# A change to a kernel

A Trainium2 kernel in raw Bass. Each change is traced through the code before it is run; then its result is given, and at the end why.

## The inputs

From the reference program:

~~~python
D_MODEL = 1024
BATCH = 1
SEQ = 256
DEPTH = 1
HEAD_DIM = 64
N_HEADS = D_MODEL // HEAD_DIM
MOBA_HEADS = N_HEADS // 2
DIL_HEADS = N_HEADS - MOBA_HEADS
MOBA_WIDTH = MOBA_HEADS * HEAD_DIM
DIL_WIDTH = DIL_HEADS * HEAD_DIM
MIX_WIDTH = MOBA_WIDTH + DIL_WIDTH
IN_WIDTH = 3 * MIX_WIDTH
MOBA_BLOCK = 256
MOBA_TOPK = 3
MOBA_Q_CHUNK = 32
DIL_PAIRS = ((128, 1), (512, 4), (2048, 16))
DIL_BLOCK = 128
REL_BUCKETS = 32
REL_MAX_EXACT = 16
REL_MAX_DIST = 2048
PEER_HEADS = 8
PEER_N_KEYS = 128
PEER_N_EXPERTS = PEER_N_KEYS * PEER_N_KEYS
PEER_TOPK = 16
PEER_DK = 128
PEER_CHUNK = 128
DEEPNORM_ALPHA = (2 * DEPTH) ** 0.25
DEEPNORM_BETA = (8 * DEPTH) ** -0.25
LN_EPS = 1e-5
NEG_INF = -1e30
kernel_name = "hybrid_moba_dilated_peer_block"
_drawn_inputs = setup_inputs
def setup_inputs(seed: int = 0) -> dict:
    key = jax.random.key(seed)
    ks = jax.random.split(key, 17)
    f32 = jnp.float32
    def nrm(k, shape, s):
        return jax.random.normal(k, shape, f32) * s
    beta = DEEPNORM_BETA
    col_scale = jnp.concatenate([
        jnp.ones((2 * MOBA_WIDTH,), f32), jnp.full((MOBA_WIDTH,), beta, f32),
        jnp.ones((2 * DIL_WIDTH,), f32), jnp.full((DIL_WIDTH,), beta, f32)])
    return {
        "x": nrm(ks[0], (BATCH, SEQ, D_MODEL), 1.0),
        "c": nrm(ks[1], (BATCH, D_MODEL), 1.0),
        "w_ada": nrm(ks[2], (DEPTH, D_MODEL, 6 * D_MODEL), 0.2 * D_MODEL ** -0.5),
        "b_ada": nrm(ks[3], (DEPTH, 6 * D_MODEL), 0.01),
        "w_in": nrm(ks[4], (DEPTH, D_MODEL, IN_WIDTH), D_MODEL ** -0.5) * col_scale,
        "rel_bias": nrm(ks[5], (N_HEADS, REL_BUCKETS), 0.2),
        "gn_moba": 1.0 + nrm(ks[6], (DEPTH, MOBA_WIDTH), 0.02),
        "gn_dil": 1.0 + nrm(ks[7], (DEPTH, DIL_WIDTH), 0.02),
        "w_out": nrm(ks[8], (DEPTH, MIX_WIDTH, D_MODEL), beta * MIX_WIDTH ** -0.5),
        "ln1_g": 1.0 + nrm(ks[9], (DEPTH, D_MODEL), 0.02),
        "ln1_b": nrm(ks[10], (DEPTH, D_MODEL), 0.02),
        "w_q_peer": nrm(ks[11], (DEPTH, D_MODEL, PEER_HEADS * PEER_DK), D_MODEL ** -0.5),
        "sub_keys": nrm(ks[12], (DEPTH, 2, PEER_N_KEYS, PEER_DK // 2), (PEER_DK // 2) ** -0.5),
        "peer_u": nrm(ks[13], (DEPTH, PEER_N_EXPERTS, D_MODEL), beta * D_MODEL ** -0.5),
        "peer_v": nrm(ks[14], (DEPTH, PEER_N_EXPERTS, D_MODEL), beta),
        "ln2_g": 1.0 + nrm(ks[15], (DEPTH, D_MODEL), 0.02),
        "ln2_b": nrm(ks[16], (DEPTH, D_MODEL), 0.02),
    }
def setup_inputs(seed=0):
    import zlib
    import numpy as np
    out = dict(_drawn_inputs(seed))
    spreads = {}
    factors = {'gn_moba': 11.416, 'gn_dil': 12.071, 'ln2_g': 8.351, 'ln2_b': 8.225}
    for name, (base, spread) in spreads.items():
        noise = np.random.default_rng([zlib.crc32(name.encode()), seed]).standard_normal(out[name].shape)
        drawn = base * np.exp(spread * noise) if base else spread * noise
        out[name] = __import__('jax').numpy.asarray(drawn.astype(out[name].dtype))
    for name, factor in factors.items():
        out[name] = (out[name] * factor).astype(out[name].dtype)
    return out
~~~

## The kernel

This version passes the check below. Parts that the changes do not touch are left out, as marked.

~~~python
import math
from contextlib import ExitStack
import numpy as np
import concourse.bass as bass
from concourse import mybir
F32 = mybir.dt.float32
I32 = mybir.dt.int32
U32 = mybir.dt.uint32
ALU = mybir.AluOpType
ACT = mybir.ActivationFunctionType
AX = mybir.AxisListType
P = 128
D = 1024
T = 256
NT = T // P
KC = D // P
HD = 64
NH = 16
CH = 512
BUCKETS = 32
ROW = 384
# ... lines 22 to 27 left out
TOPK = 16
SLOTS = PH * TOPK
PAIR = 2 * TOPK
TURNS = SLOTS // PAIR
RING = 8
WRING = 4
TAKEN = -3e38
# ... lines 35 to 84 stand in the diff
    out = [("dot", i)]
    if i < len(HEAD1):
        out += [("piece", 1, j) for j in HEAD1[i]]
    head, j = divmod(i - TOPK // 2, TOPK)
    if head >= 0 and head + 2 < NT * PH and j < PIECES:
        out += [("piece", head + 2, j)]
    out += BESIDE.get(i, [])
    if i >= SLOTS:
        out += {SLOTS + 3: [("ln2a", 0)], SLOTS + 7: [("ln2b", 0)], SLOTS + 10: [("ln2c", 0, n) for n in range(2)]}.get(i, [])
    if i == FOLD:
        out += [("fold",)]
    return out + ([("slot", i - LAG)] if i >= LAG else [])
PLAN += [step for i in range(NT * SLOTS) for step in gather_steps(i)]
PLAN += [("slot", NT * SLOTS - LAG + i) for i in range(LAG)]
# ... lines 99 to 107 stand in the diff
RING_ROUND = [RING_AT[:i].count(r) for i, r in enumerate(RING_AT)]
RING_BEFORE = [max((j for j in range(i) if RING_AT[j] == r), default=None) for i, r in enumerate(RING_AT)]
PE_SLOTS = [i for i in range(NT * SLOTS) if i not in BY_DVE]
def unit_heads(u):
    t, g, par, half = UNITS[u]
    b0, n = (0, 4) if t == 0 else (2 * half, 2)
    return b0, n, 8 * g + 4 * par + b0
class Steps:
    def __init__(self, eng, sem):
        self.eng, self.sem, self.n = eng, sem, 0
    def then(self, ins):
        ins.then_inc(self.sem, 1)
        self.n = self.n + 1
    def settle(self):
        self.eng.wait_ge(self.sem, self.n)
def build(nc, A, out):
    ctx = ExitStack()
    with ctx:
        def sb(name, shape, dt=F32):
            return ctx.enter_context(nc.sbuf_tensor(name, shape, dt))
        def sem(name):
            return ctx.enter_context(nc.semaphore(name))
# ... lines 130 to 132 left out
        xT = xT_y[:].rearrange("p (k t) -> p k t", k=KC)
        y = xT_y[:].rearrange("p (t c) -> p t c", t=NT)
        hT_yT = sb("hT_yT", [P, KC * T])
        hT = hT_yT[:].rearrange("p (k t) -> p k t", k=KC)
        x = sb("x", [P, NT, D])
        QT_h2T = sb("QT_h2T", [P, KC * T])
        QT = QT_h2T[:].rearrange("p (b t) -> p b t", b=KC)
# ... lines 140 to 143 left out
        V_x1 = sb("V_x1", [P, NT, D])
# ... lines 145 to 147 left out
        toep = T_h2[:].rearrange("p (h k) -> p h k", h=NH)
        h2_0 = sb("h2_0", [P, D])
        yT = [part.rearrange("p (k c) -> p k c", k=KC) for part in (h2_0[:], hT_yT[:, 0:D])]
        h2 = (h2_0[:], T_h2[:, 0:D])
        mod = sb("mod", [P, 4, D])
        lnw = sb("lnw", [P, 4, D])
        diag = sb("diag", [P, DIAGS, P])
        places = [wring[:, n] for n in range(WRING)] + [tile[:].rearrange("p r (k n) -> p (r k) n", n=CH) for tile in (lnw,)]
        places += [H_s[:].rearrange("p (k n) -> p k n", n=CH)]
        ln1 = H_s[:, NT * D:].rearrange("p (r c) -> p r c", r=2)
        patches = [H_s[:, 0:2 * D].rearrange("p (k n) -> p k n", n=CH), xT_y[:, D:2 * D].rearrange("p (k n) -> p k n", n=CH), V_x1[:, 1:2, 0:CH],
                   diag[:].rearrange("p (r i) c -> p r (i c)", r=1)]
        patch_of = [(i, k) for i, patch in enumerate(patches) for k in range(patch.shape[1])]
# ... lines 161 to 167 stand in the diff
        probT = probs[:, 2 * CH:].rearrange("p (u k) -> p u k", u=2)
        halves["low"] = (probs[:], xT_y[:])
        onehot = probT[0:BUCKETS, 0, 0:ROW]
        maskrow = probT[0:NH, 1, 0:ROW]
        biasrow = prob[0:NH, 0, 0:ROW]
        relT = sb("relT", [BUCKETS, NH])
        consts = sb("consts", [P, P + TOPK])
        ident, iota = consts[:, 0:P], consts[:, P:P + TOPK]
        ones = sb("ones", [P, P])
        cin = sb("cin", [P, KC])
        ctanh = sb("ctanh", [P, KC])
        cact = sb("cact", [P, KC])
        badac = sb("badac", [P, 2 * KC])
        modc = sb("modc", [P, 2 * KC])
# ... lines 182 to 204 left out
        e_all = sb("e_all", [P, NT * SLOTS], I32)
        g_all = sb("g_all", [P, NT * SLOTS])
        pre = sb("pre", [P, PAIR])
        gel = sb("gel", [P, PAIR])
        weight = sb("weight", [P, PAIR])
        bank = [ctx.enter_context(nc.psum_tensor(f"bank{i}", [P, CH], F32))[:] for i in range(8)]
# ... lines 211 to 224 stand in the diff
        sq_ready = sem("sq_ready")
        mean_ready, std_ready = sem("mean_ready"), sem("std_ready")
        inverse_ready, h2_ready, rows2_ready = sem("inverse_ready"), sem("h2_ready"), sem("rows2_ready")
        set_ready = sem("set_ready")
        dve_step, act_step = sem("dve_step"), sem("act_step")
        best_ready, bexp_ready, e_ready, g_ready = sem("best_ready"), sem("bexp_ready"), sem("e_ready"), sem("g_ready")
        slot_in = [sem(f"slot_in{i}") for i in range(RING)]
        slot_done, half_done, dve_slot_done, weight_ready = sem("slot_done"), sem("half_done"), sem("dve_slot_done"), sem("weight_ready")
        dots_ready, diag_ready = sem("dots_ready"), sem("diag_ready")
        f_taken, out_ready, out_done = sem("f_taken"), sem("out_ready"), sem("out_done")
        def tile_sum(t):
            return (bank[STEP_BANKS:], bank[:2])[t]
        def spent(eng, i):
            if i in BY_DVE:
                eng.wait_ge(dve_slot_done, BY_DVE.index(i) + 1)
            else:
                eng.wait_ge(slot_done, PE_SLOTS.index(i) + 1)
        def filled(eng, step):
            b, n = PLACE[step]
            eng.wait_ge(bank_full[b], n + 1)
            return bank[b]
        def freed(step):
            return bank_free[PLACE[step][0]]
        def settle_bank(eng, step):
# ... lines 249 to 255 stand in the diff
            arrived(eng, n, 1)
            return places[W_PLACES[n]]
        def query_weights(eng, t, i):
            if t == 0 and i < 2:
                return lambda k, w=chunk(eng, ("q", 0)): w[:, k, :]
            part = "low" if i < 2 else "high"
            eng.wait_ge(wq_in[part], 32)
            w = [half.rearrange("p (k n) -> p k n", n=CH) for half in halves[part]]
            return lambda k: w[k // (KC // 2)][:, k % (KC // 2), :]
# ... lines 265 to 271 stand in the diff
            sp.dma_start(cin[:], A["c"]).then_inc(c_in, 16)
            def load(key, halves=(0, 1)):
                n = CHUNK[key]
                src = A["w"][n].rearrange("p (k n) -> p k n", k=KC)
# ... lines 276 to 299 stand in the diff
            load(("in", 4))
            filled(sp, ("qk", 1, 1))
            load(("ada", 6))
            summed(sp, 4)
# ... lines 304 to 314 stand in the diff
            load(("ada", 10))
            filled(sp, ("qk", 3, 1))
# ... lines 317 to 329 stand in the diff
            sp.wait_ge(rows2_ready, 1)
            load_half("high", 1)
            settle_bank(sp, ("S", 7))
            load_half("high", 0)
            filled(sp, ("PV", len(UNITS) - 1))
            load_half("low", 0)
            for g in range(2):
                filled(sp, ("wo", 1, g, 1))
            sp.dma_start(lnw[0:1].rearrange("p r c -> p (r c)"), A["ln"]).then_inc(lnw_in, 16)
            filled(sp, ("yT", 1, 0))
            filled(sp, ("yT", 1, 1))
            sp.wait_ge(sq_ready, 2)
            filled(sp, ("q", 0, 3))
            load_half("low", 1)
            for t in range(NT):
                for n in range(2):
                    half = slice(CH * n, CH * n + CH)
                    sp.wait_ge(out_ready, 2 * t + n + 1)
                    sp.dma_start(out[0, P * t:P * t + P, half], V_x1[:, t, half]).then_inc(out_done, 16)
            sp.wait_ge(out_done, 16 * 2 * NT)
        @block.tensor
        def _(pe):
            def open_bank(step):
                b, n = PLACE[step]
                if n:
                    pe.wait_ge(bank_free[b], n)
                return bank[b], bank_full[b]
            def product(dst, lhs, rhs, n=KC):
                for k in range(n):
                    last = nc.tensor.matmul(dst, lhs(k), rhs(k), start=(k == 0), stop=(k == n - 1))
                return last
            def slot(i):
                t, s = divmod(i, SLOTS)
                m = PE_SLOTS.index(i)
                pe.wait_ge(diag_ready, m + 1)
                for n in range(2):
                    last = nc.tensor.matmul(tile_sum(t)[n], diag[:, m % DIAGS, :],
                                            ring[:, RING_AT[i], D + CH * n:D + CH * n + CH],
                                            start=(s == 0), stop=(s == SLOTS - 1))
# ... lines 369 to 389 stand in the diff
            for step in PLAN:
                kind = step[0]
                if kind == "fold":
                    pe.wait_ge(dve_slot_done, len(BY_DVE))
                    for n in range(2):
                        nc.tensor.matmul(tile_sum(0)[n], ident, dve_sum[:, CH * n:CH * n + CH], start=False, stop=False)
# ... lines 396 to 442 stand in the diff
                    product(dst[:], lambda k: hT[:, k, P * t:P * t + P], lambda k: w[:, k, :]).then_inc(full, 1)
                elif kind == "lnb":
                    r, n = step[1:]
                    pe.wait_ge(lnw_in, 16)
                    nc.tensor.matmul(dst[:], ones[0:1, :], lnw[0:1, r, CH * n:CH * n + CH], start=True, stop=True).then_inc(full, 1)
                elif kind == "modrow":
                    pe.wait_ge(set_ready, 1)
                    pe.wait_ge(acc_ready, step[1] + 5)
                    nc.tensor.matmul(dst[:], ones[:], acc[:, step[1] % 4, :], start=True, stop=True).then_inc(full, 1)
                elif kind == "S":
                    t, g, par, half = UNITS[step[1]]
                    b0, n, _ = unit_heads(step[1])
# ... lines 455 to 459 left out
                    for j in range(n):
                        last = nc.tensor.matmul(dst[:, keys * j:keys * j + keys], QT[r, 4 * g + b0 + j, P * t:P * t + P],
                                                KT[r, 4 * g + b0 + j, 0:keys], start=True, stop=True)
                    last.then_inc(full, 1)
                elif kind == "Tr":
                    pe.wait_ge(exp_ready, step[1] + 1)
                    pe.wait_ge(consts_in, 32)
                    for j in range(4):
                        last = nc.tensor.transpose(dst[:, P * j:P * j + P], prob[:, step[1] % 2, P * j:P * j + P], ident)
                    last.then_inc(full, 1)
                elif kind == "PV":
                    t, g, par, half = UNITS[step[1]]
                    b0, n, _ = unit_heads(step[1])
# ... lines 473 to 475 left out
                    for j in range(n):
                        c = D // 2 * g + P * (b0 + j) + HD * par
                        for kt in range(t + 1):
                            at = P * ((t + 1) * j + kt)
                            last = nc.tensor.matmul(dst[:, HD * j:HD * j + HD], probT[:, step[1] % 2, at:at + P],
                                                    V_x1[:, kt, c:c + HD], start=(kt == 0), stop=(kt == t))
                    last.then_inc(full, 1)
                elif kind == "yT":
# ... lines 484 to 487 left out
                    for j in range(4):
                        last = nc.tensor.transpose(dst[:, P * j:P * j + P], y[:, t, P * (4 * g + j):P * (4 * g + j) + P], ident)
# ... lines 490 to 495 left out
                elif kind == "hT":
                    t, i = step[1:]
                    pe.wait_ge(h2_ready, t + 1)
                    for j in range(4):
                        last = nc.tensor.transpose(dst[:, P * j:P * j + P], h2[t][:, P * (4 * i + j):P * (4 * i + j) + P], ident)
# ... lines 501 to 512 left out
                elif kind == "s":
# ... lines 514 to 517 left out
                    for j in range(2):
                        last = nc.tensor.matmul(dst[:, P * j:P * j + P], query_T(t, i)[r, j, :], skT[r, :], start=True, stop=True)
                    last.then_inc(full, 1)
        @block.scalar
        def _(act):
# ... lines 523 to 540 left out
            def weigh(i):
# ... lines 542 to 547 left out
                ins = nc.scalar.mul(weight[:, r:r + 1], gel[:, r:r + 1], g_all[:, i:i + 1])
                if i in BY_DVE:
                    ins.then_inc(weight_ready, 1)
# ... lines 551 to 560 left out
            def evacuate(step, dst, src):
                nc.scalar.copy(dst, src).then_inc(freed(step), 1)
            def deviation(i, z):
# ... lines 564 to 568 left out
                nc.scalar.activation(lnst[:, i, 4:5], lnst[:, i, 3:4], ACT.Sqrt, bias=epsc[:], scale=1.0 / D).then_inc(std_ready, 1)
            for step in PLAN:
                kind = step[0]
                if kind == "madd":
                    m = step[1]
                    src = filled(act, ("modrow", m))
                    part = mod[:, m // 2, CH * (m % 2):CH * (m % 2) + CH]
                    if m // 2 == SH2:
                        evacuate(("modrow", m), part, src[:])
                    else:
                        nc.scalar.activation(part, src[:], ACT.Identity, bias=ones[:, 0:1]).then_inc(freed(("modrow", m)), 1)
                elif kind == "qk":
# ... lines 581 to 591 stand in the diff
                    keys = P * (t + 1)
                    act.wait_ge(negmax_ready, step[1] + 1)
                    for j in range(n):
                        part = prob[:, step[1] % 2, keys * j:keys * j + keys]
                        last = nc.scalar.activation(part, part, ACT.Exp, bias=negmax[:, step[1], j:j + 1],
                                                    accum_out=psum_p[:, step[1], j:j + 1])
                    last.then_inc(exp_ready, 1)
                elif kind == "Tr":
                    if step[1] >= 2:
                        b, n = PLACE[("PV", step[1] - 2)]
                        act.wait_ge(bank_full[b], n + 1)
                    evacuate(step, probT[:, step[1] % 2, :], filled(act, step)[:])
                elif kind == "ny":
# ... lines 605 to 613 left out
                    nc.scalar.activation(ystat[:, t, 1, :], ystat[:, t, 0, :], ACT.Sqrt, bias=epsc[:],
                                         scale=1.0 / CH).then_inc(sq_ready, 1)
# ... lines 616 to 627 left out
                elif kind == "s":
                    t, i, z = step[1:]
                    act.wait_ge(patch_read, 1)
# ... lines 631 to 641 left out
        def _(dve):
# ... lines 643 to 650 left out
            def add_residual(i, gate, f, res, z):
                halves = [slice(CH * n, CH * n + CH) for n in range(2)]
                own.settle()
                for n in range(2):
                    src, ready, taken = f[n]
# ... lines 656 to 663 left out
            def gate(t, g, n):
                half = slice(CH * n, CH * n + CH)
                src = filled(dve, ("wo", t, g, n))
# ... lines 667 to 680 left out
            def dot(i):
                r = RING_AT[i]
                dve.wait_ge(slot_in[r], 16 * (RING_ROUND[i] + 1))
                nc.vector.tensor_tensor_reduce(ring[:, r, 0:D], ring[:, r, 0:D], h2[i // SLOTS], 1.0, 0.0,
                                               ALU.mult, ALU.add, pre[:, i % PAIR:i % PAIR + 1]).then_inc(dots_ready, 1)
            def add_slot(i):
# ... lines 687 to 689 left out
                if m == 0:
                    filled(dve, ("v", 0, 1))
                    ins = nc.vector.tensor_scalar(dve_sum, values, weight[:, r:r + 1], None, ALU.mult)
                else:
                    dve.wait_ge(dve_slot_done, m)
                    ins = nc.vector.scalar_tensor_tensor(dve_sum, values, weight[:, r:r + 1], dve_sum, ALU.mult, ALU.add)
                ins.then_inc(dve_slot_done, 1)
            def route(head, piece):
# ... lines 698 to 701 left out
                here = slice(TOPK * head, TOPK * head + TOPK)
                own.settle()
                if piece == 0:
                    dve.wait_ge(consts_in, 32)
                    for z in range(2):
                        settle_bank(dve, ("s", t, h // 2, z))
                    for z in range(2):
                        own.then(nc.vector.max(v16[:, z, 0:8], both[:, z, :]))
                elif piece == 1:
                    for z in range(2):
                        own.then(nc.vector.match_replace(swork[:, z, :], v16[:, z, 0:8], both[:, z, :], TAKEN))
                    own.then(nc.vector.max_index(i16[:, 0, 0:8], v16[:, 0, 0:8], both[:, 0, :]))
                elif piece == 2:
                    for z in range(2):
# ... lines 716 to 721 stand in the diff
                    own.then(nc.vector.max_index(i16[:, 0, 8:16], v16[:, 0, 8:16], swork[:, 0, :]))
                elif piece == 4:
                    own.then(nc.vector.max(best[:, 0:8], cand[:, 0, :]))
                    own.then(nc.vector.max_index(i16[:, 1, 8:16], v16[:, 1, 8:16], swork[:, 1, :]))
                elif piece == 5:
                    own.then(nc.vector.match_replace(cand[:, 1, :], best[:, 0:8], cand[:, 0, :], TAKEN))
# ... lines 728 to 745 left out
                else:
                    nc.vector.scalar_tensor_tensor(e_all[:, here], eij[:, 0, :], float(NK), eij[:, 1, :],
                                                   ALU.mult, ALU.add).then_inc(e_ready, 1)
                    dve.wait_ge(bexp_ready, head + 1)
                    own.then(nc.vector.reciprocal(bsum[:, 1:2], bsum[:, 0:1]))
                    own.settle()
                    nc.vector.tensor_scalar(g_all[:, here], bexp[:], bsum[:, 1:2], None, ALU.mult).then_inc(g_ready, 1)
            for step in PLAN:
                kind = step[0]
                if kind == "bias":
                    dve.wait_ge(bias_in, 48)
                    src = filled(dve, step)
# ... lines 758 to 808 stand in the diff
                    b0, n, j0 = unit_heads(u)
                    keys = P * (t + 1)
# ... lines 811 to 817 stand in the diff
                    view = prob[:, u % 2, :].rearrange("p (j k) -> p j k", j=n)
                    nc.vector.scalar_tensor_tensor(view, src[:].rearrange("p (j k) -> p j k", j=n), SCALE,
                                                   toep[:, j0:j0 + n, 0:keys][:, :, ::-1], ALU.mult, ALU.add).then_inc(freed(step), 1)
                    settle_bank(dve, step)
                    nc.vector.tensor_reduce(negmax[:, u, 0:n], view, AX.X, ALU.max, negate=True).then_inc(negmax_ready, 1)
                elif kind == "PV":
                    u = step[1]
                    t, g, par, half = UNITS[u]
                    b0, n, _ = unit_heads(u)
# ... lines 827 to 829 left out
                    src = filled(dve, step)
                    dst = y[:, t, :].rearrange("p (g b z c) -> p g b z c", g=2, z=2, c=HD)[:, g, b0:b0 + n, par, :]
                    nc.vector.tensor_tensor(dst, src[:, 0:HD * n].rearrange("p (j c) -> p j c", j=n),
                                            prec[:, u, 0:n].unsqueeze(2).broadcast_to([P, n, HD]), ALU.mult).then_inc(freed(step), 1)
                elif kind == "xa":
                    t = step[1]
                    dve.wait_ge(x_in, 16)
# ... lines 837 to 846 left out
                elif kind == "rows2":
                    dve.wait_ge(ln1_in, 16)
# ... lines 849 to 854 left out
                    nc.vector.tensor_tensor(mod[:, SH2, :], mod[:, SH2, :], ln1[:, 1, :], ALU.add).then_inc(rows2_ready, 1)
                elif kind == "yT":
                    t, g = step[1:]
                    dve.wait_ge(gnsk_in, 32)
                    src = filled(dve, step)
# ... lines 860 to 964 left out
    feeds, A = {}, {}
# ... lines 966 to 968 left out
        A[name] = nc.dram_tensor(f"in_{name}", v.shape, mybir.dt.from_np(v.dtype), kind="ExternalInput").ap()
    A["scratch"] = nc.dram_tensor("scratch", (NH, ROW), F32, kind="Internal").ap()
# ... lines 971 to 974 left out
~~~

## The check

Each version is built for the chip and then run in the instruction-level simulator with its race detector on. The run must end, and the outputs must be finite and agree with the reference within bounds. A version can fail by a data race, a semaphore race, a deadlock, NaN or inf, wrong values, a read of memory that it has not written, or a refusal by the build. The simulator fills memory that was never written with NaN and refuses most reads of bytes that still belong to an earlier tile.

## Change 1, to the kernel above

~~~diff
--- before.py
+++ after.py
@@ -35,50 +35,52 @@
 DIAGS = 4
 PIECES = 12
 EXP_PIECE = 7
-STREAM = [("ada", 0), ("ada", 2), ("in", 0), ("ada", 1), ("ada", 3), ("in", 1), ("ada", 4), ("in", 2), ("in", 3), ("ada", 5),
+STREAM = [("ada", 0), ("in", 0), ("ada", 1), ("in", 1), ("ada", 2), ("ada", 3), ("in", 2), ("in", 3), ("ada", 4), ("ada", 5),
           ("in", 4), ("ada", 6), ("ada", 7), ("ada", 8), ("ada", 9), ("in", 5), ("out", 0), ("ada", 10), ("out", 1), ("q", 0),
           ("ada", 11), ("q", 1)]
+QUARTERS = 4
 LN_PLACE, H_PLACE = 4, 5
-W_PLACES = [0, 1, LN_PLACE, 2, 3, H_PLACE, 1, 0, 2, 3, LN_PLACE, H_PLACE, 1, 3, H_PLACE, 2, 1, 3, LN_PLACE, 3]
+W_PLACES = [0, LN_PLACE, 1, H_PLACE, 2, 3, 0, 2, 1, 3, LN_PLACE, H_PLACE, 1, 3, H_PLACE, 2, 1, 3, LN_PLACE, 3]
 W_ROUND = [W_PLACES[:n].count(place) for n, place in enumerate(W_PLACES)]
-W_ORDER = [0, 2, 1, 3, 4, 5, 6, 7, 8, 9, 10, 11]
-BY_PE = {2: (3, 7)}
+W_FIRST = [2, 2, 2, 2, 0, 0]
 NARROW = [4, 5, 6, 7, 0, 1]
 WIDE = [2, 3] + NARROW
-WIDE_FROM = 44
+WIDE_FROM = 36
 G1, SH2, SC2, G2 = range(4)
 UNITS = [(0, 0, 0, 0), (0, 0, 1, 0), (0, 1, 0, 0), (0, 1, 1, 0), (1, 1, 0, 0), (1, 1, 0, 1), (1, 1, 1, 0), (1, 1, 1, 1),
          (1, 0, 0, 0), (1, 0, 0, 1), (1, 0, 1, 0), (1, 0, 1, 1)]
 FIRST = (0, 1)
+AFTER_HEAD0 = [("piece", 1, j) for j in range(6)] + [("S", 5), ("PV", 4), ("v", 0, 1), ("gelu",)]
 PLAN = (
-    [("qkz", 0, 0), ("qkz", 0, 1), ("qkz", 1, 0), ("wsum", 0), ("bias",), ("qkz", 1, 1), ("modz", 0), ("warm", 2), ("modk", 2, 3), ("modp", 0), ("warm", 1),
-     ("modk", 2, 7), ("warm", 1), ("wsum", 2), ("modc", 0), ("qkh", 0, 0), ("qkh", 0, 1), ("wsum", 1), ("modp", 1),
-     ("qkh", 1, 0), ("wsum", 3), ("modc", 1), ("qkh", 1, 1), ("qk", 0, 0), ("qk", 0, 1), ("qk", 1, 0), ("qk", 1, 1), ("wsum", 4),
-     ("S", 0), ("S", 1), ("v", 0, 0), ("wsum", 5), ("qk", 2, 0), ("Tr", 0), ("Tr", 1), ("modrow", 0), ("madd", 0), ("PV", 0), ("PV", 1),
-     ("wsum", 6), ("qk", 2, 1), ("modrow", 1), ("madd", 1), ("wsum", 7), ("yT", 0, 0), ("qk", 3, 0), ("modrow", 2), ("madd", 2), ("wsum", 8),
-     ("modrow", 3), ("madd", 3), ("qk", 3, 1), ("wsum", 9), ("S", 2), ("S", 3), ("modrow", 4), ("madd", 4), ("v", 1, 0), ("wsum", 10),
-     ("modrow", 5), ("madd", 5), ("Tr", 2), ("Tr", 3), ("wo", 0, 0, 0), ("PV", 2), ("PV", 3), ("ny", 0),
-     ("wo", 0, 0, 1), ("yT", 0, 1), ("modrow", 6), ("xa", 0), ("wo", 0, 1, 0), ("wo", 0, 1, 1), ("rows2",), ("madd", 6), ("ln1a", 0),
-     ("v", 1, 1), ("ln1b", 0), ("wsum", 11), ("hT", 0, 0), ("hT", 0, 1), ("S", 4), ("q", 0, 0),
-     ("s", 0, 0, 0), ("s", 0, 0, 1), ("Tr", 4), ("modrow", 7)]
+    [("qkz", c, i) for c in range(2) for i in range(2)] + [("wsum", 0), ("bias",), ("warm",), ("modc", 0)]
+    + [step for h in range(QUARTERS - 1) for step in (
+        ("wsum", h + 1), ("qkh", h, 0, 0), ("qkh", h, 0, 1), ("qkh", h, 1, 0), ("modc", h + 1), ("qkh", h, 1, 1))]
+    + [("qk", 0, 0), ("qk", 0, 1), ("qk", 1, 0), ("qk", 1, 1),
+       ("S", 0), ("S", 1), ("v", 0, 0), ("wsum", 4), ("wsum", 5), ("qk", 2, 0), ("Tr", 0), ("Tr", 1), ("modrow", 0), ("madd", 0), ("PV", 0), ("PV", 1),
+       ("wsum", 6), ("qk", 2, 1), ("modrow", 1), ("madd", 1), ("yT", 0, 0), ("wsum", 7), ("qk", 3, 0), ("modrow", 2), ("madd", 2), ("wsum", 8),
+       ("modrow", 3), ("madd", 3), ("qk", 3, 1), ("wsum", 9), ("S", 2), ("S", 3), ("modrow", 4), ("madd", 4), ("v", 1, 0), ("wsum", 10),
+       ("modrow", 5), ("madd", 5), ("Tr", 2), ("Tr", 3), ("wo", 0, 0, 0), ("PV", 2), ("PV", 3), ("ny", 0),
+       ("wo", 0, 0, 1), ("yT", 0, 1), ("xa", 0), ("wo", 0, 1, 0), ("wo", 0, 1, 1), ("rows2",), ("ln1a", 0),
+       ("v", 1, 1), ("ln1b", 0), ("wsum", 11), ("hT", 0, 0), ("hT", 0, 1), ("S", 4), ("q", 0, 0), ("wsumb", 11),
+       ("s", 0, 0, 0), ("s", 0, 0, 1), ("modrow", 6), ("Tr", 4), ("madd", 6), ("modrow", 7)]
     + [("piece", 0, j) for j in range(EXP_PIECE + 1)]
     + [("q", 0, 1), ("s", 0, 1, 0), ("s", 0, 1, 1)]
     + [("piece", 0, j) for j in range(EXP_PIECE + 1, PIECES)]
-    + [("madd", 7), ("S", 5), ("PV", 4), ("v", 0, 1), ("gelu",)]
+    + [("madd", 7)] + AFTER_HEAD0
 )
-HEAD1 = [(0,), (1, 2), (3,), (4, 5), (6,), (7,), (8,), (9, 10), (11,)]
+HEAD1 = [(6,), (7,), (8,), (9,), (10,), (11,)]
 LAG = 2
-BY_DVE = [i for i in range(16, 112) if i % 16 in (2, 4, 5, 12)]
+BY_DVE = [i for i in range(16, 112) if i % 16 in (2, 4, 5)]
 FOLD = 114
 BESIDE = {
-    1: [("vcopy", 0, 1)], 5: [("Tr", 5)], 7: [("PV", 5)],
-    8: [("S", 6), ("S", 7)], 10: [("Tr", 6), ("Tr", 7)], 12: [("PV", 6), ("PV", 7)], 13: [("yT", 1, 1)],
-    14: [("S", 8), ("S", 9)], 16: [("Tr", 8), ("Tr", 9)], 18: [("PV", 8), ("PV", 9)],
-    20: [("S", 10), ("S", 11)], 22: [("Tr", 10), ("Tr", 11)], 24: [("PV", 10), ("PV", 11)], 25: [("ny", 1)], 26: [("yT", 1, 0)],
-    27: [("q", 0, 2)], 29: [("s", 0, 2, 0)], 30: [("s", 0, 2, 1)], 31: [("wo", 1, 1, 1)], 33: [("wo", 1, 1, 0)], 34: [("xa", 1)],
-    36: [("wo", 1, 0, 1)], 38: [("wo", 1, 0, 0)], 39: [("ln1a", 1)], 41: [("ln1b", 1)], 44: [("hT", 1, 0)], 45: [("hT", 1, 1)],
-    52: [("q", 0, 3)], 54: [("s", 0, 3, 0)], 55: [("s", 0, 3, 1)], 62: [("q", 1, 2)], 68: [("q", 1, 3)], 74: [("q", 1, 0)], 80: [("q", 1, 1)],
-    116: [("x1", 0)], 119: [("x1", 1)],
+    0: [("Tr", 5)], 2: [("PV", 5)],
+    3: [("S", 6), ("S", 7)], 5: [("Tr", 6), ("Tr", 7)], 7: [("PV", 6), ("PV", 7)], 9: [("S", 8), ("S", 9), ("yT", 1, 1)],
+    11: [("Tr", 8), ("Tr", 9)], 13: [("PV", 8), ("PV", 9)],
+    15: [("S", 10), ("S", 11)], 17: [("Tr", 10), ("Tr", 11)], 19: [("PV", 10), ("PV", 11)], 20: [("ny", 1)], 21: [("yT", 1, 0)],
+    22: [("wo", 1, 1, 1)], 24: [("wo", 1, 1, 0)], 25: [("xa", 1)], 26: [("wo", 1, 0, 1)], 28: [("wo", 1, 0, 0)], 29: [("ln1a", 1)],
+    31: [("ln1b", 1)], 32: [("q", 0, 2)], 34: [("s", 0, 2, 0)], 35: [("s", 0, 2, 1)], 37: [("hT", 1, 0)], 38: [("hT", 1, 1)],
+    44: [("q", 0, 3)], 46: [("s", 0, 3, 0)], 47: [("s", 0, 3, 1)], 52: [("q", 1, 2)], 116: [("x1", 0)], 119: [("x1", 1)],
+    60: [("q", 1, 3)], 68: [("q", 1, 0)], 76: [("q", 1, 1)],
 } | {84 + 2 * i + z: [("s", 1, i, z)] for i in range(4) for z in range(2)} | {96 + 2 * j: [("lnb", j // 2, j % 2)] for j in range(8)}
 def gather_steps(i):
     turn, s = divmod(i, TOPK)
@@ -99,9 +101,9 @@
 PLAN += [("ln2a", 1), ("ln2b", 1), ("ln2c", 1, 0), ("ln2c", 1, 1)]
 CHUNK = {key: n for n, key in enumerate(STREAM)}
 STEP_BANKS = 6
-NO_FILL = ("qkz", "qkh", "modz", "modp", "modk", "warm", "vcopy", "gelu", "ny", "xa", "rows2", "ln1a", "ln1b", "x1", "piece", "madd", "wsum", "dot", "slot", "fold", "ln2a", "ln2b", "ln2c")
+NO_FILL = ("qkz", "qkh", "warm", "wsumb", "gelu", "ny", "xa", "rows2", "ln1a", "ln1b", "x1", "piece", "madd", "wsum", "dot", "slot", "fold", "ln2a", "ln2b", "ln2c")
 FILLS = [s for s in PLAN if s[0] not in NO_FILL]
-APART = [("bias",), ("modc", 0)] + [("wo", 0, 1, n) for n in range(2)]
+APART = [("bias",)] + [("modc", h) for h in range(QUARTERS)] + [("wo", 0, 1, n) for n in range(2)]
 PLACE = {s: (n % STEP_BANKS, n // STEP_BANKS) for n, s in enumerate(s for s in FILLS if s not in APART)}
 PLACE |= {s: (STEP_BANKS + n % 2, n // 2) for n, s in enumerate(APART)}
 RING_AT = [(NARROW[i % len(NARROW)] if i < WIDE_FROM else WIDE[(i - WIDE_FROM) % RING]) for i in range(NT * SLOTS)]
@@ -161,7 +163,7 @@
         halves = {"high": (T_h2[:, NT * D:], H_s[:, NT * D:])}
         acc = sb("acc", [P, 4, CH])
         dve_sum = hT_yT[:, D:2 * D]
-        nought = acc[0:1, 3, :]
+        nought = acc[:, 3, :]
         probs = sb("probs", [P, 4 * CH])
         qT_first = [acc[:, 1 - i, 0:2 * P].rearrange("p (h c) -> p h c", h=2) for i in range(2)]
         prob = probs[:, 0:2 * CH].rearrange("p (u k) -> p u k", u=2)
@@ -211,14 +213,17 @@
         bank_full = [sem(f"bank_full{i}") for i in range(len(bank))]
         bank_free = [sem(f"bank_free{i}") for i in range(len(bank))]
         w_in = [[sem(f"w_in{i}_{z}") for z in range(2)] for i in range(len(places))]
-        c_in, badac_in, bias_in, xT_in, consts_in, x_in, rows_in, ln1_in, gnsk_in = (sem(n) for n in (
-            "c_in", "badac_in", "bias_in", "xT_in", "consts_in", "x_in", "rows_in", "ln1_in", "gnsk_in"))
+        c_in, badac_in, bias_in, consts_in, x_in, rows_in, ln1_in, gnsk_in = (sem(n) for n in (
+            "c_in", "badac_in", "bias_in", "consts_in", "x_in", "rows_in", "ln1_in", "gnsk_in"))
         lnw_in = sem("lnw_in")
+        xT_in = [sem(f"xT_in{i}") for i in range(2)]
+        first_in = [sem(f"first_in{i}") for i in range(QUARTERS)]
+        quarter_in = [[sem(f"quarter_in{c}_{h}") for h in range(QUARTERS)] for c in range(2)]
         rows_zero = sem("rows_zero")
         patch_read = sem("patch_read")
         patch_in = [sem(f"patch_in{i}") for i in range(len(patches))]
         wq_in = {"high": sem("wq_high_in"), "low": sem("wq_low_in")}
-        biasrow_out, hankel_in = sem("biasrow_out"), sem("hankel_in")
+        biasrow_out, hankel_in = sem("biasrow_out"), [sem(f"hankel_in{g}") for g in range(2)]
         tanh_ready, cact_ready, hT_ready = sem("tanh_ready"), sem("cact_ready"), sem("hT_ready")
         acc_ready = sem("acc_ready")
         negmax_ready, exp_ready = sem("negmax_ready"), sem("exp_ready")
@@ -249,7 +254,7 @@
             b, n = PLACE[step]
             eng.wait_ge(bank_free[b], n + 1)
         def arrived(eng, n, z):
-            eng.wait_ge(w_in[W_PLACES[n]][z], 16 * (W_ROUND[n] + 1))
+            eng.wait_ge(w_in[W_PLACES[n]][z], 16 * (W_ROUND[n] + W_FIRST[W_PLACES[n]]))
         def chunk(eng, key):
             n = CHUNK[key]
             arrived(eng, n, 0)
@@ -265,7 +270,7 @@
         def query_T(t, i):
             return qT_first[i] if t == 0 and i < 2 else qT[:, t, 2 * i:2 * i + 2]
         def summed(eng, c):
-            eng.wait_ge(acc_ready, W_ORDER.index(c) + 1)
+            eng.wait_ge(acc_ready, c + 1)
         block = ctx.enter_context(nc.Block())
         @block.sync
         def _(sp):
@@ -276,24 +281,47 @@
                 for z in halves:
                     half = slice(KC // 2 * z, KC // 2 * (z + 1))
                     sp.dma_start(places[W_PLACES[n]][:, half], src[:, half]).then_inc(w_in[W_PLACES[n]][z], 16)
-            load(("ada", 0))
-            load(("ada", 2))
-            sp.dma_start(xT, A["xT"].rearrange("p (k t) -> p k t", k=KC)).then_inc(xT_in, 16)
-            load(("in", 0), (0,))
-            load(("ada", 1))
-            load(("ada", 3))
-            load(("in", 1), (0,))
-            load(("in", 0), (1,))
-            load(("in", 1), (1,))
+            def load_modulation(h):
+                dst = places[W_PLACES[CHUNK[("ada", h)]]]
+                pieces = range(0, KC, 2) if h == 0 else range(0, KC, 4)
+                for k in pieces:
+                    rows = slice(k, k + pieces.step)
+                    done = first_in[k // 2] if h == 0 else w_in[W_PLACES[CHUNK[("ada", h)]]][k // 4]
+                    for part in range(2):
+                        src = A["w"][CHUNK[("ada", 2 * part + h // 2)]].rearrange("p (k n) -> p k n", k=KC)
+                        here, there = slice(T * part, T * part + T), slice(T * (h % 2), T * (h % 2) + T)
+                        sp.dma_start(dst[:, rows, here], src[:, rows, there]).then_inc(done, 16)
+            def load_quarter(c, h):
+                n = CHUNK[("in", c)]
+                rows = slice(2 * h, 2 * h + 2)
+                src = A["w"][n].rearrange("p (k n) -> p k n", k=KC)
+                sp.dma_start(places[W_PLACES[n]][:, rows], src[:, rows]).then_inc(quarter_in[c][h], 16)
+            def load_bias(g):
+                shifts = bass.AP(A["scratch"].tensor, 1 + NH // 2 * g * ROW, [[1, P], [ROW, NH // 2], [1, T]])
+                sp.dma_start(toep[:, NH // 2 * g:NH // 2 * (g + 1)], shifts).then_inc(hankel_in[g], 16)
+            xT_src = A["xT"].rearrange("p (k t) -> p k t", k=KC)
+            load_modulation(0)
+            sp.dma_start(xT[:, 0:2], xT_src[:, 0:2]).then_inc(xT_in[0], 16)
+            load_quarter(0, 0)
+            load_modulation(1)
+            load_quarter(1, 0)
+            sp.dma_start(xT[:, 2:KC], xT_src[:, 2:KC]).then_inc(xT_in[1], 16)
+            load_quarter(0, 1)
+            load_modulation(2)
+            load_quarter(1, 1)
+            load_quarter(0, 2)
+            load_modulation(3)
+            load_quarter(1, 2)
+            load_quarter(0, 3)
+            load_quarter(1, 3)
             sp.wait_ge(biasrow_out, 16)
-            shifts = bass.AP(A["scratch"].tensor, 1, [[1, P], [ROW, NH], [1, T]])
-            sp.dma_start(toep, shifts).then_inc(hankel_in, 16)
-            filled(sp, ("modc", 0))
-            load(("ada", 4))
+            load_bias(0)
             summed(sp, 0)
             load(("in", 2))
-            summed(sp, 1)
+            summed(sp, 2)
             load(("in", 3))
+            load(("ada", 4))
+            load_bias(1)
             summed(sp, 3)
             load(("ada", 5))
             filled(sp, ("qk", 0, 1))
@@ -304,11 +332,11 @@
             load(("ada", 7))
             summed(sp, 5)
             load(("ada", 8))
-            sp.dma_start(x[:], A["x"].rearrange("(t p) c -> p t c", p=P)).then_inc(x_in, 16)
             summed(sp, 6)
             load(("ada", 9))
             filled(sp, ("qk", 2, 1))
             load(("in", 5))
+            sp.dma_start(x[:], A["x"].rearrange("(t p) c -> p t c", p=P)).then_inc(x_in, 16)
             summed(sp, 7)
             load(("out", 0))
             summed(sp, 8)
@@ -317,13 +345,13 @@
             load(("out", 1))
             summed(sp, 9)
             sp.wait_ge(hT_ready, KC)
+            sp.dma_start(ln1.rearrange("p r c -> p (r c)"), A["ln"][:, 0:2 * D].broadcast_to([P, 2 * D])).then_inc(ln1_in, 16)
+            summed(sp, 10)
+            load(("q", 0))
             last = A["w"][CHUNK[("ada", 11)]].rearrange("p (k n) -> p k n", k=KC)
             for i, patch in enumerate(patches):
                 n = patch_of.index((i, 0))
                 sp.dma_start(patch, last[:, n:n + patch.shape[1]]).then_inc(patch_in[i], 16)
-            sp.dma_start(ln1.rearrange("p r c -> p (r c)"), A["ln"][:, 0:2 * D].broadcast_to([P, 2 * D])).then_inc(ln1_in, 16)
-            summed(sp, 10)
-            load(("q", 0))
             def load_half(part, z):
                 n = CHUNK[("q", 1 if part == "high" else 0)]
                 sp.dma_start(halves[part][z], A["w"][n, :, 2 * D * z:2 * D * z + 2 * D]).then_inc(wq_in[part], 16)
@@ -369,21 +397,19 @@
                     if s == SLOTS - 1 and n == 0:
                         last.then_inc(half_done, 1)
                 last.then_inc(slot_done, 1)
-            def column_sums(dst, c, opened):
-                summed(pe, c)
-                for j in range(4):
-                    last = nc.tensor.matmul(dst[:, 4 * c + j:4 * c + j + 1], acc[:, c, P * j:P * j + P], ones[:, 0:1],
-                                            start=not opened, stop=not opened or (c == 2 and j == 3))
-                return last
-            def projection(dst, c, i, parts):
+            def projection(dst, c, i, quarters):
                 n = CHUNK[("in", (0, 1, 3, 4)[c])]
                 w = places[W_PLACES[n]]
+                per = KC // QUARTERS
                 for j in range(2):
-                    for k in range(KC // 2 * parts[0], KC // 2 * (parts[-1] + 1)):
-                        if i == 0 and j == 0 and k % (KC // 2) == 0:
-                            arrived(pe, n, 2 * k // KC)
-                        if c == 0 and i == 0 and j == 0:
-                            pe.wait_ge(hT_ready, k + 1)
+                    for k in range(per * quarters[0], per * (quarters[-1] + 1)):
+                        if i == 0 and j == 0:
+                            if c < 2 and k % per == 0:
+                                pe.wait_ge(quarter_in[c][k // per], 16)
+                            if c >= 2 and k % (KC // 2) == 0:
+                                arrived(pe, n, 2 * k // KC)
+                            if c == 0:
+                                pe.wait_ge(hT_ready, k + 1)
                         last = nc.tensor.matmul(dst[:, T * j:T * j + T], w[:, k, P * (2 * i + j):P * (2 * i + j) + P],
                                                 hT[:, k, :], start=(k == 0 and c >= 2), stop=(k == KC - 1 and (j == 1 or c >= 2)))
                 return last
@@ -396,47 +422,34 @@
                 if kind == "slot" and step[1] not in BY_DVE:
                     i = step[1]
                     if i == 0:
-                        for step_apart in APART:
+                        for step_apart in APART[-2:]:
                             settle_bank(pe, step_apart)
                     if i == SLOTS:
                         for b in range(2):
                             pe.wait_ge(bank_free[b], sum(1 for place in PLACE.values() if place[0] == b))
                     slot(i)
-                if kind == "modp":
-                    pe.wait_ge(set_ready, 1)
-                    dst = bank[PLACE[("modc", 0)][0]] if step[1] == 0 else open_bank(("modc", 1))[0]
-                    column_sums(dst, step[1], step[1] == 0)
-                if kind == "modz":
-                    nc.tensor.matmul(open_bank(("modc", 0))[0][:, 0:2 * KC], nought[:, 0:P], nought[:, 0:2 * KC], start=True, stop=False)
-                if kind == "warm":
-                    w = places[W_PLACES[CHUNK[("ada", 0)]]]
-                    arrived(pe, CHUNK[("ada", 0)], 0)
-                    for _ in range(step[1]):
-                        nc.tensor.matmul(bank[STEP_BANKS - 1][:, 0:T], ones[:], w[:, 0, 0:T], start=True, stop=True)
-                if kind == "modk":
-                    c, k = step[1:]
-                    n = CHUNK[("ada", c)]
-                    arrived(pe, n, 2 * k // KC)
-                    pe.wait_ge(cact_ready, 1)
-                    for j in range(4):
-                        nc.tensor.matmul(bank[PLACE[("modc", 0)][0]][:, 4 * c + j:4 * c + j + 1], places[W_PLACES[n]][:, k, P * j:P * j + P],
-                                         cact[:, k:k + 1], start=False, stop=False)
                 if kind == "qkz":
                     pe.wait_ge(set_ready, 1)
-                    nc.tensor.matmul(open_bank(("qk",) + step[1:])[0], nought[:, 0:P], nought, start=True, stop=False)
+                    nc.tensor.matmul(open_bank(("qk",) + step[1:])[0], ones[:], nought, start=True, stop=False)
+                if kind == "warm":
+                    nc.tensor.matmul(bank[PLACE[("modc", 0)][0]], ones[:], nought, start=True, stop=True)
                 if kind == "qkh":
-                    projection(bank[PLACE[("qk",) + step[1:]][0]], *step[1:], (0,))
+                    h, c, i = step[1:]
+                    projection(bank[PLACE[("qk", c, i)][0]], c, i, (h,))
                 if kind in NO_FILL:
                     continue
-                dst, full = open_bank(step) if kind != "modc" and (kind != "qk" or step[1] >= 2) else (bank[PLACE[step][0]], bank_full[PLACE[step][0]])
+                dst, full = open_bank(step) if kind != "qk" or step[1] >= 2 else (bank[PLACE[step][0]], bank_full[PLACE[step][0]])
                 if kind == "bias":
                     pe.wait_ge(bias_in, 48)
                     nc.tensor.matmul(dst[0:NH, 0:ROW], relT[:], onehot, start=True, stop=True).then_inc(full, 1)
                 elif kind == "modc":
-                    column_sums(dst, 2 + step[1], step[1] == 0).then_inc(full, 1)
+                    summed(pe, step[1])
+                    for j in range(4):
+                        last = nc.tensor.matmul(dst[:, j:j + 1], acc[:, step[1], P * j:P * j + P], ones[:, 0:1], start=True, stop=True)
+                    last.then_inc(full, 1)
                 elif kind == "qk":
                     c, i = step[1:]
-                    projection(dst, c, i, (1,) if c < 2 else (0, 1)).then_inc(full, 1)
+                    projection(dst, c, i, range(QUARTERS)[-1:] if c < 2 else range(QUARTERS)).then_inc(full, 1)
                 elif kind == "v":
                     g, t = step[1:]
                     w = chunk(pe, ("in", 2 + 3 * g))
@@ -581,11 +594,11 @@
                     c, i = step[1:]
                     dst = (QT, KT)[c % 2][:, 4 * (c // 2) + 2 * i:4 * (c // 2) + 2 * i + 2, :]
                     evacuate(step, dst, filled(act, step)[:].rearrange("p (j t) -> p j t", j=2))
-                elif (kind == "v" and step[1:] != (0, 1)) or kind == "vcopy":
+                elif kind == "v":
                     g, t = step[1:]
                     if t == 1 and g == 0:
                         summed(act, 11)
-                    evacuate(("v", g, t), V_x1[:, t, CH * g:CH * g + CH], filled(act, ("v", g, t))[:])
+                    evacuate(step, V_x1[:, t, CH * g:CH * g + CH], filled(act, step)[:])
                 elif kind == "S":
                     t = UNITS[step[1]][0]
                     _, n, _ = unit_heads(step[1])
@@ -716,6 +729,8 @@
                         own.then(nc.vector.max(v16[:, z, 8:16], swork[:, z, :]))
                     own.then(nc.vector.max_index(i16[:, 1, 0:8], v16[:, 1, 0:8], both[:, 1, :]))
                 elif piece == 3:
+                    if head == 0:
+                        filled(dve, ("modrow", 6))
                     own.then(nc.vector.tensor_tensor(cand[:, 0, :].rearrange("p (i j) -> p i j", i=TOPK),
                                                      v16[:, 0, :].unsqueeze(2).broadcast_to(square),
                                                      v16[:, 1, :].unsqueeze(1).broadcast_to(square), ALU.add))
@@ -758,51 +773,58 @@
                     nc.vector.tensor_tensor(biasrow[:, ::-1], src[0:NH, 0:ROW], maskrow, ALU.add).then_inc(freed(step), 1)
                 elif kind == "modc":
                     h = step[1]
-                    dve.wait_ge(badac_in, 16)
-                    src = filled(dve, step)
-                    here = [tile.rearrange("p (s h k) -> p s h k", s=2, h=2)[:, :, h, :] for tile in (modc[:], src[:, 0:2 * KC], badac[:])]
-                    nc.vector.tensor_tensor(*here, ALU.add).then_inc(freed(step), 1)
+                    per = KC // QUARTERS
+                    if h == 0:
+                        dve.wait_ge(badac_in, 16)
+                        own.then(nc.vector.tensor_scalar(badac[:, KC:], badac[:, KC:], 1.0, None, ALU.add))
+                        own.settle()
+                    src = filled(dve, step)[:, 0:2 * per].rearrange("p (s k) -> p s k", s=2)
+                    here = [tile[:].rearrange("p (s k) -> p s k", s=2)[:, :, per * h:per * h + per] for tile in (modc, badac)]
+                    nc.vector.tensor_tensor(here[0], src, here[1], ALU.add).then_inc(freed(step), 1)
                     settle_bank(dve, step)
-                    own.then(nc.vector.tensor_scalar(here[0][:, 1], here[0][:, 1], 1.0, None, ALU.add))
-                    own.settle()
-                    dve.wait_ge(xT_in, 16)
-                    for k in range(KC // 2 * h, KC // 2 * (h + 1)):
+                    dve.wait_ge(xT_in[min(h, 1)], 16)
+                    for k in range(per * h, per * (h + 1)):
                         nc.vector.tensor_scalar(hT[:, k, :], xT[:, k, :], modc[:, KC + k:KC + k + 1], modc[:, k:k + 1],
                                                 ALU.mult, ALU.add).then_inc(hT_ready, 1)
-                elif kind == "wsum":
+                elif kind in ("wsum", "wsumb"):
                     c = step[1]
                     n = CHUNK[("ada", c)]
                     patched = c == 11
-                    if patched:
-                        dve.wait_ge(patch_in[0], 16)
-                    else:
-                        w = places[W_PLACES[n]]
-                        arrived(dve, n, 0)
-                    if c >= 4:
-                        filled(dve, ("modc", c % 2) if c < 8 else ("modrow", c - 8))
-                    dve.wait_ge(cact_ready, 1)
                     part = acc[:, c % 4, :]
-                    first = patches[0][:, 0, :] if patched else w[:, 0, :]
-                    if c < 4:
-                        own.then(nc.vector.tensor_scalar(part, first, cact[:, 0:1], None, ALU.mult))
-                    else:
-                        dve.wait_ge(rows_in, 16)
-                        row = mod[:, (c - 4) // 2, CH * (c % 2):CH * (c % 2) + CH]
-                        own.then(nc.vector.scalar_tensor_tensor(part, first, cact[:, 0:1], row, ALU.mult, ALU.add))
-                    ks = [k for k in range(1, KC) if k not in BY_PE.get(c, ())]
+                    ks = range(KC // 2) if step == ("wsum", 11) else range(KC // 2, KC) if kind == "wsumb" else range(KC)
+                    if kind == "wsum":
+                        if c >= 4:
+                            filled(dve, ("modc", c % 4) if c < 8 else ("modrow", c - 8))
+                        dve.wait_ge(cact_ready, 1)
                     for k in ks:
-                        if patched and patch_of[k][1] == 0:
-                            dve.wait_ge(patch_in[patch_of[k][0]], 16)
-                        if not patched and k == KC // 2:
-                            arrived(dve, n, 1)
+                        if patched:
+                            i, r = patch_of[k]
+                            row = patches[i][:, r, :]
+                            if r == 0:
+                                dve.wait_ge(patch_in[i], 16)
+                        else:
+                            row = places[W_PLACES[n]][:, k, :]
+                            if c == 0 and k % 2 == 0:
+                                dve.wait_ge(first_in[k // 2], 32)
+                            if c > 0 and k % (KC // 2) == 0:
+                                arrived(dve, n, 2 * k // KC)
+                        if k == 0 and c < 4:
+                            own.then(nc.vector.tensor_scalar(part, row, cact[:, 0:1], None, ALU.mult))
+                            continue
+                        if k == 0:
+                            dve.wait_ge(rows_in, 16)
+                            before = mod[:, (c - 4) // 2, CH * (c % 2):CH * (c % 2) + CH]
+                        else:
+                            own.settle()
+                            before = part
+                        ins = nc.vector.scalar_tensor_tensor(part, row, cact[:, k:k + 1], before, ALU.mult, ALU.add)
+                        if k == KC - 1:
+                            ins.then_inc(acc_ready, 1)
+                        else:
+                            own.then(ins)
+                    if step == ("wsum", 11):
                         own.settle()
-                        if patched and patch_of[k] == (1, 0):
-                            dve.sem_inc(patch_read, 1)
-                        row = patches[patch_of[k][0]][:, patch_of[k][1], :] if patched else w[:, k, :]
-                        ins = nc.vector.scalar_tensor_tensor(part, row, cact[:, k:k + 1], part, ALU.mult, ALU.add)
-                        if k != ks[-1]:
-                            own.then(ins)
-                    ins.then_inc(acc_ready, 1)
+                        dve.sem_inc(patch_read, 1)
                 elif kind == "S":
                     u = step[1]
                     t, g, par, half = UNITS[u]
@@ -811,7 +833,8 @@
                     src = filled(dve, step)
                     if u == 0:
                         dve.wait_ge(biasrow_out, 16)
-                        dve.wait_ge(hankel_in, 16)
+                    if t == 0 and par == 0:
+                        dve.wait_ge(hankel_in[g], 16)
                     if u >= 2:
                         b, m = PLACE[("Tr", u - 2)]
                         dve.wait_ge(bank_full[b], m + 1)
~~~

### Trace

1. Hunks in order.
- Schedule constants: `STREAM` and `W_PLACES` are reordered; `W_FIRST`, `QUARTERS` and `AFTER_HEAD0` are new; `W_ORDER` and `BY_PE` go; `PLAN`, `HEAD1`, `BY_DVE` and `BESIDE` change.
- `NO_FILL` and `APART`: four `modc` steps now sit in the two apart banks.
- `nought` becomes `acc[:, 3, :]`, all 128 partitions.
- Semaphores: `xT_in` and `hankel_in` become pairs; `first_in` (4) and `quarter_in` (2x4) are new.
- `arrived`: the threshold becomes `16 * (W_ROUND[n] + W_FIRST[W_PLACES[n]])`.
- `summed`: `c + 1`.
- Sync queue: `load_modulation`, `load_quarter` and `load_bias`; later loads are reordered.
- TensorE: `projection` runs by quarters; `qkz`, `warm` and `modc` are new forms.
- ScalarE: `vcopy` goes.
- VectorE: a wait in piece 3, `modc` by quarter, `wsum`/`wsumb`, and the split `hankel_in` wait.

2. Places by hand. `STREAM` numbers ada0=0, in0=1, ada1=2, in1=3, ada2=4, ada3=5, in2=6, in3=7, ada4=8, ada5=9, in4=10, ada6=11. `W_PLACES` begins 0, 4, 1, 5, 2, 3, 0, 2, 1, 3, 4, 5. So ada0 and in2 share place 0; ada1 and ada4 place 1; ada2 and in3 place 2; ada3 and ada5 place 3; in0 and in4 place 4; in1 and ada6 place 5. These six pairs need their counts checked against the new `arrived`.

3. Are the banks of the new `modc` steps sound? `APART` is bias, modc0..3, wo, wo: banks 6,7,6,7,6,7,6 with rounds 0,0,1,1,2,2,3. `open_bank` waits `bank_free[b]` >= round. modc1 in bank 6 needs the bias free, modc2 in bank 7 needs modc0 free. Each VectorE read increments `freed(step)`, so the chain closes. `warm` writes bank 7 before modc0 opens it on the same engine, and TensorE matmuls complete in program order. `APART[-2:]` waits for the last user of each bank, which covers the earlier ones.

4. Can `wsum` 3 overwrite `nought` while TensorE reads it? On VectorE, `wsum` 3 follows `modc` 0, which did `filled(dve, step)`. That count comes from a TensorE matmul behind the four `qkz` and the `warm`, so those reads are over. Who zeroes the enlarged `nought` is in lines left out; the `set_ready` wait before the first read is printed.

5. Early counts. `load_modulation(0)`: `pieces = range(0, 8, 2)`, so k=0,2,4,6; each sends two DMAs of 16 to `first_in[k // 2]`, total 32. `wsum` 0 waits `first_in[k // 2]` >= 32 at even k. Only the full count is used, which is what the Trainium skill's DMA page asks for. `load_modulation(1)`: `range(0, 8, 4)`, k=0 and 4; two DMAs each to `w_in[1][0]` and `w_in[1][1]`, giving 32 each. `arrived` for n=2: 16*(0+2)=32. Met. `quarter_in[c][h]` gets 16 and waits 16, for c=0,1 and h=0..3. `xT_in[min(h, 1)]` gets 16 each and covers chunks 0..1 and 2..7, matching `per * h` onward.

6. Ordering up to the first projections. VectorE runs wsum 0, bias, modc 0, wsum 1, modc 1, and so on. TensorE's `modc` h waits `acc_ready` >= h+1, given at k=7 of `wsum` h, ahead of VectorE's wait on that bank. `hT_ready` then reaches 2, 4, 6, 8, and `projection(..., (h,))` at c=0 waits k+1, at most 2h+2. `qkh` h follows `modc` h on TensorE. No cycle here. After `modc` 3 and the last `qkh` comes `qk` for c=0,1 with quarter 3, then `S` 0 and 1, then `v` 0 0.

7. Bias halves: `hankel_in[0]` is waited by u=0 (t=0, par=0, g=0), `hankel_in[1]` by u=2. u=1, u=3 and the later units follow in VectorE order. Each gets one DMA of 16. Closed by the two `load_bias` calls, which wait only on `biasrow_out` and `acc_ready` events already reachable.

8. Reuse of places. Question: does `arrived` match every second tenant?
- Place 1, ada4: threshold 16*(1+2)=48; increments 32+16=48. Met.
- Place 2, in3: 48; ada2 32 plus 16. Met.
- Place 3, ada5: 48; met likewise.
- Place 4, in4: 16*(1+0)=16; in0 used `quarter_in`, so one load gives 16. Met.
- Place 5, ada6: 16; met likewise.
- Place 0, in2: `W_ROUND[6]` = `[0,4,1,5,2,3].count(0)` = 1 and `W_FIRST[0]` = 2, so the threshold is 48. Its first tenant ada0 went through `done = first_in[k // 2] if h == 0 else ...`, adding nothing to `w_in[0]`. `load(("in", 2))` adds 16 to `w_in[0][0]` and 16 to `w_in[0][1]`. Total 16 against 48.

9. Can another increment arrive? Place 0 occurs in `W_PLACES` only at positions 0 and 6, and `w_in` is incremented in the printed sync code only by `load` and `load_modulation`. A hidden increment on another queue is unlikely: before the change place 0 received exactly 16 for ada0 and 16 for in2, and `arrived` asked 16 then 32, so extra counts would have let those waits pass early. Nothing supplies the missing 32.

10. Who waits? `("v", 0, 0)` on TensorE calls `chunk(pe, ("in", 2 + 3 * g))` with g=0, hence `arrived(eng, 6, 0)`: `w_in[0][0]` >= 48. TensorE stops there, after `S` 1. `("qk", 2, 0)`, `("Tr", 0)` and all later products are behind it. ScalarE stops at `filled(act, ("v", 0, 0))`. VectorE can finish wsum 4 and 5 and get as far as steps that need a later TensorE bank. The sync queue stops at a `filled` on `("qk", 2, 1)` at the latest. None of them can raise `w_in[0][0]`, so it holds on every schedule.

11. Remaining places, briefly. `wsumb` begins at k=4 with `own.settle()`, so its partial sum is visible. In the first half, `patch_read` is raised after `own.settle()`. The `ln1` and patch loads move around `summed(sp, 10)`, but that code runs after the stall. `x` now loads after in5, also past the stall. Some tenants of those buffers lie in lines left out.

12. Weighing. Banks, `nought`, `first_in` and `quarter_in` hold up on the printed lines, and no earlier race or illegal operand was found. The fault met first is the count on place 0: `W_FIRST[0]` assumes 32 increments that `load_modulation(0)` sends to `first_in`. The forecast is a hang at `("v", 0, 0)`, whether reported by the build or the simulator.

Verdict before the run: it deadlocks (chance of passing: 3 in 100).

### Result

The version deadlocked.

~~~text
DeadlockException: Deadlock detected!
simulate(): machine quiescent with 19 timeline(s) still parked — deadlock:
  core 0 I-110: parked on SemWait { wait: SyncWait { sync_type: semaphore, id: 165, ant_name: Some("acc_ready"), wait_mode: sem_ge_imm, wait_value: Some(7), wait_reg: None }, receive_overhead_ns: 0 }
  core 0 I-1847: parked on SemWait { wait: SyncWait { sync_type: semaphore, id: 100, ant_name: Some("bank_full0"), wait_mode: sem_ge_imm, wait_value: Some(2), wait_reg: None }, receive_overhead_ns: 8 }
  core 0 I-292: parked on SemWait { wait: SyncWait { sync_type: semaphore, id: 116, ant_name: Some("w_in0_0"), wait_mode: sem_ge_imm, wait_value: Some(48), wait_reg: None }, receive_overhead_ns: 12 }
[cut]
~~~

## Trying a fix

Steps 8 to 10 found it: `w_in0_0` parked at 48 is TensorE's `("v", 0, 0)`, and `bank_full0` at 2 is ScalarE's wait for it. Place 0's first tenant counts in `first_in`, so `W_FIRST[0]` must be 0, as for places 4 and 5.

~~~diff
--- before.py
+++ after.py
@@ -43,5 +43,5 @@
 W_PLACES = [0, LN_PLACE, 1, H_PLACE, 2, 3, 0, 2, 1, 3, LN_PLACE, H_PLACE, 1, 3, H_PLACE, 2, 1, 3, LN_PLACE, 3]
 W_ROUND = [W_PLACES[:n].count(place) for n, place in enumerate(W_PLACES)]
-W_FIRST = [2, 2, 2, 2, 0, 0]
+W_FIRST = [0, 2, 2, 2, 0, 0]
 NARROW = [4, 5, 6, 7, 0, 1]
 WIDE = [2, 3] + NARROW
~~~

With `W_FIRST[0]` at 0, `in` 2 has threshold 16 * (1 + 0) = 16 on each half, exactly what `load(("in", 2))` adds. `ada` 0 itself never calls `arrived`, and place 0 has no later tenant in `W_PLACES`. Places 1 to 3 keep 32 then 48, so they stay right. The risk is a second fault behind the stall, in the moved patch and `ln1` loads or the retimed ring, part of which rests on lines left out. Chance of passing: 87 in 100.

The patched version passed the check.

The run confirms the count: with `W_FIRST[0]` at 0 the check ends and passes; the patched version was not run on a chip. The patch cures the fault, since the wait still asks for the whole of `load(("in", 2))`. It gives up no overlap and no part of the change. The feared second fault in the moved loads or the ring did not show in the simulator.

## Why change 1 failed

The deciding rule, from the code: a threshold must cover 16 for each DMA that really signals that semaphore, up to and including that tenant's, and must not ask for more than can arrive while the waiter is held. Before the change `arrived` added 1 to `W_ROUND[n]` for every place, and each tenant added one 16 to each `w_in` half that was waited for, so the rounds matched.

A chip would hang too (not run): the Trainium skill's page on debugging hangs lists an unsatisfiable semaphore wait as a cause.

The trace in hindsight. Steps 8 to 10 decided it, and they hold: the message prints step 8's threshold, and its other waits agree with step 10's picture of the engines that stop behind TensorE. The recount gives the same figures for the other five second tenants: 48, 48, 48, 16 and 16.

Step 4 leaves the zeroing of `nought` to left-out lines, step 9 calls a hidden increment unlikely rather than excluding it, and step 11 leaves some buffer tenants to left-out lines. The deadlock excludes an increment that would have filled the count. The patched version, which differs from the failing one only in `W_FIRST`, passed, so neither of the other two made the check fail.

To carry over. When some loads move from a shared semaphore to their own, recount for each buffer what every tenant still adds to the shared semaphore, and compare the running total with the threshold of each wait on it.
